# A change to a kernel

A Trainium2 kernel in raw Bass for eight cores. Each change is traced through the code before it is run; then its result is given, and at the end why.

## The inputs

From the reference program:

~~~python
D_MODEL = 1024
BATCH = 2
SEQ = 16384
DEPTH = 4
DEC_BATCH = 8
DEC_SEQ = 32
PAST_LEN = 4096
CHUNK = 64
D_MIX = D_MODEL
D_A = D_MIX // 2
N_A_HEADS = 4
A_HEAD_DIM = D_A // N_A_HEADS
GMLP_CHUNK = 128
D_B = D_MIX // 4
POOL_WINDOWS = (2, 4, 8, 16)
N_POOL_GROUPS = len(POOL_WINDOWS)
POOL_GROUP = D_B // N_POOL_GROUPS
POOL_HIST = max(POOL_WINDOWS) - 1
D_C = D_MIX - D_A - D_B
CONV_W = 3
CONV_HIST = CONV_W - 1
D_IN = 2 * D_A + D_B + 3 * D_C
D_FF = 11 * D_MODEL // 4
EPS = 1e-6
kernel_name = 'hybrid_stream_gmlp_pool_shortconv'
def setup_inputs(seed: int = 0) -> dict:
    key = jax.random.key(seed)
    ks = jax.random.split(key, 24)
    f32 = jnp.float32
    nrm = lambda k, s, sc: jax.random.normal(k, s, f32) * sc
    return {
        'x_prompt': nrm(ks[0], (BATCH, SEQ, D_MODEL), 1.0),
        'x_sample': nrm(ks[1], (DEC_BATCH, DEC_SEQ, D_MODEL), 1.0),
        'state_pool': nrm(ks[2], (DEPTH, DEC_BATCH, POOL_HIST, D_B), 1.0),
        'state_conv': nrm(ks[3], (DEPTH, DEC_BATCH, CONV_HIST, D_C), 1.0),
        'state_ffn_conv': nrm(ks[4], (DEPTH, DEC_BATCH, CONV_HIST, 2 * D_FF), 1.0),
        'norm1_g': 1.0 + nrm(ks[5], (DEPTH, D_MODEL), 0.02),
        'w_in': nrm(ks[6], (DEPTH, D_MODEL, D_IN), D_MODEL ** -0.5),
        'w_s': nrm(ks[7], (DEPTH, N_A_HEADS, GMLP_CHUNK, GMLP_CHUNK), 0.5 * GMLP_CHUNK ** -0.5),
        'b_s': 1.0 + nrm(ks[8], (DEPTH, N_A_HEADS, GMLP_CHUNK), 0.1),
        'w_pool': nrm(ks[9], (DEPTH, N_POOL_GROUPS, POOL_GROUP, POOL_GROUP), POOL_GROUP ** -0.5),
        'pool_scale': 1.0 + nrm(ks[10], (DEPTH, D_B), 0.1),
        'w_conv': nrm(ks[11], (DEPTH, CONV_W, D_C), CONV_W ** -0.5),
        'w_out': nrm(ks[12], (DEPTH, D_MIX, D_MODEL), D_MIX ** -0.5),
        'norm2_g': 1.0 + nrm(ks[13], (DEPTH, D_MODEL), 0.02),
        'w_up': nrm(ks[14], (DEPTH, D_MODEL, 2 * D_FF), D_MODEL ** -0.5),
        'w_fconv': nrm(ks[15], (DEPTH, CONV_W, 2 * D_FF), CONV_W ** -0.5),
        'b_fconv': nrm(ks[16], (DEPTH, 2 * D_FF), 0.02),
        'w_down': nrm(ks[17], (DEPTH, D_FF, D_MODEL), D_FF ** -0.5),
        'final_g': 1.0 + nrm(ks[18], (D_MODEL,), 0.02),
    }
~~~

## The kernel

This version passes the check below. Parts that the changes do not touch are left out, as marked.

~~~python
import numpy as np
import concourse.bass as bass
import concourse.mybir as mybir
from contextlib import ExitStack
from concourse.bass_utils import run_bass_kernel_spmd
F32 = mybir.dt.float32
BF16 = mybir.dt.bfloat16
F16 = mybir.dt.float16
ALU = mybir.AluOpType
AF = mybir.ActivationFunctionType
D = 1024
KC = 8
DEPTH = 4
DFF = 2816
NJ = 22
NCH = 44
# ... lines 17 to 20 left out
HALO = 384
GAP = 2
PX = 14
# ... lines 24 to 26 left out
NSLOT = 8
SLOT = KC * 256
# ... lines 29 to 45 left out
NCST = O_M01 + 2
class Tile:
    def __init__(self, idx, tok0, T, cut, last, out=None):
# ... lines 49 to 62 left out
        self.first = idx == 0
# ... lines 64 to 70 left out
    def n1(self, l):
        if self.first and l == 0:
# ... lines 73 to 85 left out
NBACK = 2
LEAD = NJ - NBACK
NSH = 5
DN_ORDER = [(m, gi) for gi in range(2) for m in range(2)] + [(m, gi) for m in range(2, NSH) for gi in range(2)] + \
    [(m, gi) for gi in range(2) for m in range(NSH, KC)]
OUT_KS = [0, 1, 2, 3, 6, 7, 4, 5]
# ... lines 92 to 98 stand in the diff
def seven(n):
    return n >= DEPTH and n % DEPTH < DEPTH - 1
def npos(n):
    return P_DN + (len(DN_SEVEN) if seven(n) else 2 * KC)
FIRST = [0]
for _n in range(5 * DEPTH):
# ... lines 105 to 111 stand in the diff
    mid = t.D[l] + half
    todo = [(j, [(a0, a1)], 0) for j in range(NFRONT)] + [(j, [(b0, b1)], 1) for j in range(NFRONT)]
    todo += [(j, [(a0, mid), (mid, b1)], 1) for j in range(NFRONT, LEAD)]
    todo += [(j, [(a0, a1)], 0) for j in range(LEAD, NJ)] + [(j, [(b0, b1)], 1) for j in range(LEAD, NJ)]
    out, at, had = [], 0, {}
    for p, (j, cols, ui) in enumerate(todo):
# ... lines 118 to 122 left out
        before = [had[s] for s in spots if s in had]
# ... lines 124 to 130 left out
        self.at = at
# ... lines 132 to 134 left out
class Line:
    def __init__(self, eng):
        self.eng = eng
        self.past = {}
        self.dma_start = eng.dma_start
    def wait_ge(self, sem, value):
        if self.past.get(sem.name, 0) < value:
            self.past[sem.name] = value
            self.eng.wait_ge(sem, value)
PE_SEMS = ["pin", "pv", "pu", "pmix", "pgate", "ppool", "pout", "pn", "pup", "pdn"]
ACT_SEMS = ["hist", "keep", "acc", "p", "seed", "vt", "vf", "u", "qc", "saved", "yp", "sq", "ln", "rs", "ev", "ups", "silu",
# ... lines 146 to 153 stand in the diff
        nc, counts = program(counts)
    return nc
def program(known):
    nc = bass.Bass("TRN2", target_bir_lowering=False)
    tiles = TILES
    TMAX = max(t.T for t in tiles)
# ... lines 160 to 162 left out
    def din(name, shape):
        return nc.dram_tensor(name, list(shape), F32, kind="ExternalInput").ap()
    def dout(name, shape):
        return nc.dram_tensor(name, list(shape), F32, kind="ExternalOutput").ap()
    xT = din("xT", [128, KC, NTOK + GAP + SAMP])
    cst_d = din("cst", [128, NCST])
# ... lines 169 to 181 left out
    w_dn_d = din("w_dn_r", [DEPTH, KC, 2, 128, BLK])
    seven_d = nc.dram_tensor("w_seven", [DEPTH - 1, KC // 2, 128, 7 * BLK], F16, kind="Internal").ap()
# ... lines 184 to 191 left out
    cst = sb("cst_t", [128, NCST], F32)
# ... lines 193 to 197 left out
    ring = sb("ring", [128, NSLOT, SLOT], BF16)
    xbuf = [sb("m_x0", [128, KC, TMAX], F32), sb("m_x1", [128, KC, T1], F32)]
# ... lines 200 to 208 left out
    fix = sb("fix", [128, DEPTH * NCH, 2], F32)
# ... lines 210 to 243 left out
    s_hid = cv.skip([128, NJ, TW], F16)
    s_f = [[cv.skip([128, 2, FW], F32) for _ in range(NF)] for _ in range(2)]
    s_end = cv.skip([128, 3, 448], F16)
    ub = (cv.top + 63) // 64 * 64
    cv.t = sb("union", [128, ub // 4], F32)
    u_b, vt, P, A1, A2, acc, Q, d_b = [cv.view(s) for s in (s_u, s_vt, s_P, s_A1, s_A2, s_acc, s_Q, s_d)]
    hid_t = cv.view(s_hid)
    first_sq = cv.view((s_hid[0], [128, KC, 512], BF16))
    end_t = cv.view(s_end)
# ... lines 253 to 259 stand in the diff
    nq = [cv.t[:, nqo + i * SQW:nqo + (i + 1) * SQW] for i in range(6)]
    ycf = ycat_t[:].rearrange("p a b -> p (a b)").bitcast(F32)
    yq = [ycf[:, i * SQW:(i + 1) * SQW] for i in range(7)]
    xflat = xbuf[1][:].rearrange("p a b -> p (a b)")
    ioff = [0]
    def ix(n, dt=F32):
# ... lines 266 to 281 left out
    ps = nc.alloc_psum_tensor("ps", [128, 8, 512], F32)
    def C(off, n=1):
        return cst[:, off:off + n]
    S = {}
    value = {}
    steps = {}
    def up(name, *step):
        value[name] = value.get(name, 0) + 1
        steps[(name,) + step] = value[name]
        return S[name], 1
    def up16(name, *step):
        value[name] = value.get(name, 0) + 16
        steps[(name,) + step] = value[name]
        return S[name], 16
    def at(name, *step):
        return S[name], known[(name,) + step] if known else 1
    def slot(n, pos):
        i = FIRST[n] + pos
        return ("fast%d" if seven(n) and pos >= P_DN else "ring%d") % (i % NSLOT), i
    def wview(n, pos):
        return (ring16 if pos >= P_DN else ring)[:, (FIRST[n] + pos) % NSLOT, :]
    def freed_by(n, pos):
        if pos < P_V:
            return "pin", n, 1, pos, 1
        if pos < P_U:
            return "pv", n, tiles[n // DEPTH].chunks(n % DEPTH)[-1][0] // 128
        if pos < P_GB:
            return "pu", n, 2 * (pos - P_U) + 1, 1
        if pos < P_OUT:
            return "pgate", n, 1, 1
        if pos < P_UP:
            return "pout", n, 1, 2 * (pos - P_OUT) + 1
        if pos < P_DN:
            pl = plan_of(tiles[n // DEPTH], n % DEPTH)
            return "pup", n, max(p for p, it in enumerate(pl) if it[0] == pos - P_UP), 1
        if seven(n):
            return ("pdn", n) + DN_SEVEN[pos - P_DN]
        return "pdn", n, 1, (pos - P_DN) // 2
    def w_source(n, pos):
# ... lines 321 to 329 left out
        if pos < P_DN:
            return w_up_d[l, pos - P_UP]
        if seven(n):
            c, q = DN_SEVEN[pos - P_DN]
            return seven_d[l, q][:, LEFT[c] * BLK:(LEFT[c] + 1) * BLK]
        return w_dn_d[l, (pos - P_DN) // 2, (pos - P_DN) % 2]
    def w_place(n, pos):
        return wview(n, pos)[:, 0:BLK] if pos >= P_DN else wview(n, pos)
    def sums(t, i):
        w = (t.T - t.D[0]) // 2
        if i < NPAIR - 1:
# ... lines 341 to 390 left out
    def dn_norm(n, gi):
        return ("n1", n + 1, gi) if n % DEPTH < DEPTH - 1 else ("nf", n // DEPTH, gi)
# ... lines 393 to 396 left out
    for t in tiles[:-1]:
        held[t.idx] = [("st%d" % (2 * t.idx % 4 + gi), 2 * t.idx + gi + 1) for gi in range(2)]
    def tensor_program(eng):
# ... lines 400 to 427 left out
        def h1_half(t, l, n, i, k):
            if t.first and l == 0 or i < 2:
                pe.wait_ge(*at("h", "n1", n, i, k))
        def mixer(t, l, n):
            T = t.T
            halves = t.halves(l)
            def project(gi, s_, j, steps_):
# ... lines 435 to 439 left out
                pe.wait_ge(*at(*slot(n, P_IN + s_)))
# ... lines 441 to 447 left out
            def v_chunk(t0, L):
# ... lines 449 to 451 left out
                for half in range(2):
                    pe.wait_ge(*at(*slot(n, P_V + half)))
                if t.first and l == 0:
# ... lines 455 to 481 left out
            for m in range(4):
                wv = wview(n, P_U + m // 2).rearrange("p (t k m) -> p t k m", t=2, k=KC)
                for gi, (c0, c1) in enumerate(halves):
                    b = take("u", n, m, gi)
                    bank_of["pu", n, m, gi] = b
                    pe.wait_ge(*at(*slot(n, P_U + m // 2)))
# ... lines 488 to 491 left out
            for gi, (q0, q1) in enumerate(halves):
                pieces = [(cs, max(cs, q0), min(cs + 128, q1)) for cs in range(q0 // 128 * 128, q1, 128)]
                banks = [take("ya", n, gi, hd) for hd in range(4)]
                pe.wait_ge(*at("prep", "bias"))
                o_ = l * BSW
                for hd in range(4):
# ... lines 498 to 500 left out
                    while i < len(pieces):
# ... lines 502 to 506 left out
                        elif a > cs or e_ < cs + 128:
# ... lines 508 to 522 left out
                pe.wait_ge(*at("prep", "mask"))
                for cs, a, e_ in pieces:
                    pe.wait_ge(*at("vt", n, cs // 128))
                for hd in range(4):
                    b = banks[hd]
                    for pi, (cs, a, e_) in enumerate(pieces):
# ... lines 529 to 537 left out
                for j in range(2):
                    b = take("yg", n, gi, j)
                    bank_of["pgate", n, gi, j] = b
                    pe.wait_ge(*at(*slot(n, P_GB)))
# ... lines 542 to 544 left out
                for j in range(2):
                    b = take("yp", n, gi, j)
                    bank_of["ppool", n, gi, j] = b
                    pe.wait_ge(*at("wp"))
# ... lines 549 to 553 left out
                for m in range(KC):
# ... lines 555 to 557 left out
                    pe.wait_ge(*at(*slot(n, P_OUT + m // 2)))
                    for i, k in enumerate(OUT_KS):
# ... lines 560 to 567 left out
        def ffn(t, l, n):
            lag = up_lag(t, l)
            done = 0
            for p, (j, cols, ui, fi, fh, _) in enumerate(plan_of(t, l)):
# ... lines 572 to 574 left out
                for t_ in range(2):
# ... lines 576 to 578 left out
                    for i, (a, e_) in enumerate(cols):
# ... lines 580 to 582 left out
                        pe.wait_ge(*at(*slot(n, P_UP + j)))
                        if a == 0:
                            if not t.first:
# ... lines 586 to 597 left out
            for p, (j, cols, ui, fi, fh, _) in enumerate(plan_of(t, l)):
# ... lines 599 to 605 left out
        def down(t, l, n, last_hid):
            opened = {}
            def part(m, gi, ka, kb):
# ... lines 609 to 613 left out
                for k in range(ka, kb):
                    wv = wview(n, P_DN + 2 * m + k % 2)
                    pe.wait_ge(*at(*slot(n, P_DN + 2 * m + k % 2)))
# ... lines 617 to 621 left out
            for g, (m, gi) in enumerate(DN_ORDER):
                if (m, gi) == (NSH + 1, 1):
                    ones(dn_norm(n, 0))
# ... lines 625 to 627 left out
                part(m, gi, LEAD if m < 2 else 0, NJ)
                if l == DEPTH - 1 and not t.last and g in (0, 2):
                    ones(("n1", n + 1, g // 2))
        def down_seven(t, l, n, last_hid):
            w = (t.T - t.D[l]) // 2
            where = {}
# ... lines 634 to 640 stand in the diff
                pe.wait_ge(*at(*slot(n, P_DN + DN_SEVEN.index((c, q)))))
                wv = wview(n, P_DN + DN_SEVEN.index((c, q)))
                if c == 2:
                    pe.wait_ge(*at("p1", n, q))
                if c == 3:
                    pe.wait_ge(*at("xpart" if q < 2 else "xd", n, q, 22))
                if c == 4:
                    pe.wait_ge(*at("xd" if q < 2 else "xpart", n, q, 22))
                for i in range(ia, ib):
                    if c == 1:
                        pe.wait_ge(*at("hid", n, last_hid[2 * i, 0]))
                    elif c == 2:
                        pe.wait_ge(*at("hid", n, last_hid[2 * i + 1, 0]))
                    elif c == 3:
                        pe.wait_ge(*at("hid", n, last_hid[2 * i + 1, 1]))
                    elif c == 5:
                        pe.wait_ge(*at("mixv" if i == NPAIR - 1 else "mixp", n, i, 1))
                    elif c == 6:
                        pe.wait_ge(*at("mixv", n, i, 2))
                    elif c == 7:
                        pe.wait_ge(*at("mixv" if i == NPAIR - 1 else "mixp", n, i, 3))
                    else:
                        pe.wait_ge(*at("mixv", n, i, 4))
                    if (c, q, i) == (5, 3, 5):
                        ones(dn_norm(n, 0))
                    mm = eng.matmul(ps[:, b, 0:w], wv[:, i * 128:(i + 1) * 128], right(t, c, i), start=c in (1, 5, 6, 7) and i == 0,
                                    stop=i == NPAIR - 1,
                                    skip_group_check=c in (2, 3, 4))
                if ib == NPAIR:
# ... lines 670 to 678 stand in the diff
            org[0] = t.base
            for l in range(DEPTH):
                mixer(t, l, t.idx * DEPTH + l)
                ffn(t, l, t.idx * DEPTH + l)
        ones(("nf", len(tiles) - 1, 1))
    def scalar_program(eng):
# ... lines 685 to 687 left out
        def square(nid, k, m=None):
            x = xbuf[tile_of(nid).idx % 2]
# ... lines 690 to 704 left out
            emptied[place] = ("add",) + nid + (k,) if k < KC - 2 else sum_step(nid)
            eng.activation(out=scratch(nid, si), in_=x[:, m, a:e_], func=AF.Square).then_inc(*up("sq", *nid, k))
        def root(nid):
            a, e_ = span(nid)
            act.wait_ge(*at("cst"))
# ... lines 710 to 714 left out
        def direct(nid, buf, off, step):
            x = xbuf[0]
            a, e_ = span(nid)
            for k in range(0, KC, step):
                if k == 0:
                    act.wait_ge(*at(*{0: ("xa",), 2: ("xc",), 1: ("xe",)}[nid[2]]))
                if k == 4 and nid[2] == 0:
                    act.wait_ge(*at("xb"))
                sq = eng.activation(out=buf[:, k, off:off + e_ - a], in_=x[:, k, a:e_], func=AF.Square)
            sq.then_inc(*up("dsa", *nid))
        def mixer(t, l, n):
# ... lines 726 to 728 left out
            if n:
                act.wait_ge(*at("pdn", n - 1, *((3, 3) if seven(n - 1) else (1, KC - 1))))
                if not t.first:
# ... lines 732 to 735 left out
            if not t.first:
                act.wait_ge(*at("keep", n - DEPTH))
# ... lines 738 to 743 left out
            def take_p(gi, j):
# ... lines 745 to 748 left out
                ins = eng.activation(out=P[:, j, 16 + c0:16 + e_], in_=ps[:, b, 0:e_ - c0], func=AF.Copy)
                if e_ < c1:
                    ins = eng.activation(out=P[:, j, 16 + PX + e_:16 + PX + c1], in_=ps[:, b, e_ - c0:c1 - c0], func=AF.Copy)
                ins.then_inc(*up("p", n, gi, j))
            def take_v(t0, L):
# ... lines 754 to 757 left out
                if t.last and L < 128:
                    if l:
                        act.wait_ge(*at("vst", l - 1))
# ... lines 761 to 811 left out
            for m in range(4):
                for gi, (c0, c1) in enumerate(halves):
# ... lines 814 to 816 left out
            for gi, (q0, q1) in enumerate(halves):
# ... lines 818 to 826 left out
        def ffn(t, l, n):
# ... lines 828 to 840 left out
            for p, (j, cols, ui, fi, fh, before) in enumerate(plan):
                np_, w = len(cols), cols[0][1] - cols[0][0]
                if p == 2 * NFRONT and not t.last:
                    act.wait_ge(*at("h", "n2", n, 1, KC - 1))
                    eng.activation(out=hhist[:, l, :, :], in_=h[:, :, T:T + 2], func=AF.Copy).then_inc(*up("keep", n))
# ... lines 846 to 871 left out
            for g, (m, gi) in enumerate(DN_ORDER):
                if (m, gi) == (NSH + 1, 1):
                    root(dn_norm(n, 0))
# ... lines 875 to 877 left out
                square(dn_norm(n, gi), m)
        def down_seven(t, l, n):
            w = (t.T - t.D[l]) // 2
            def first(q):
# ... lines 882 to 884 left out
            def summed(gi, k):
                m = SUM_ORDER[gi][k]
                act.wait_ge(*at("xd", n, m // 2, 10 * (m % 2 + 1) + gi + 1))
                square(dn_norm(n, gi), k, m)
            for q in range(2):
                first(q)
            for gi, k in ((0, 0), (1, 0), (0, 1), (1, 1), (1, 2), (0, 2), (1, 3), (0, 3)):
                summed(gi, k)
            for q in range(2, 4):
                act.wait_ge(*at("u2", n, q - 2))
                first(q)
# ... lines 896 to 898 left out
            root(dn_norm(n, 0))
            for k in range(5, KC):
                summed(1, k)
        eng.dma_start(out=xbuf[0][:, 4:8, 96:tiles[0].cin[0]], in_=xT[:, 4:8, 96:tiles[0].cin[0]]).then_inc(*up16("xb"))
# ... lines 903 to 910 left out
    def vector_program(eng):
        dve = Line(eng)
        def scale(nid, ka, kb):
            a, e_ = span(nid)
            t = tile_of(nid)
            x = xbuf[t.idx % 2]
            dve.wait_ge(*at("rs", *nid))
            for k in range(ka, kb):
                if nid == ("n1", 0, 1) and k == 0:
                    dve.wait_ge(*at("xe",))
                if nid == ("n1", 0, 2) and k == 0:
                    dve.wait_ge(*at("xc"))
# ... lines 923 to 932 left out
        def finish_sum(nid):
# ... lines 934 to 936 left out
            eng.tensor_tensor(out=pair, in0=pair, in1=last, op=ALU.add).then_inc(*up("pp", *nid))
            dve.wait_ge(*at("add", *nid, KC - 3))
            dve.wait_ge(*at("pp", *nid))
            eng.tensor_tensor(out=accb[:, acc_at[nid], 0:n], in0=total(nid), in1=pair, op=ALU.add).then_inc(*up("sumv", *nid))
        def masks():
# ... lines 942 to 947 left out
            eng.tensor_tensor(out=wsC[:], in0=wsCf[0:LC], in1=maskC[0:LC].rearrange("p (a b) -> p a b", a=1).broadcast_to([LC, nm, LC]),
                              op=ALU.mult).then_inc(*up("prep", "mask"))
            dve.wait_ge(*at("ie"))
            eng.tensor_copy(out=bsh, in_=bsf).then_inc(*up("prep", "b0"))
            dve.wait_ge(*at("prep", "b0"))
            eng.tensor_tensor(out=bsr, in0=bsf, in1=bsh, op=ALU.subtract).then_inc(*up("prep", "b1"))
            dve.wait_ge(*at("prep", "b1"))
            eng.tensor_scalar(out=bsf, in0=bsh, scalar1=C(O_M01), scalar2=None, op0=ALU.mult).then_inc(*up("prep", "b2"))
            dve.wait_ge(*at("prep", "b2"))
            eng.scalar_tensor_tensor(out=bs2[:], in0=bsr, scalar=C(O_M01 + 1), in1=bsf, op0=ALU.mult,
                                     op1=ALU.add).then_inc(*up("prep", "bias"))
        def sample_rows():
            wf = cst[:, O_WF:O_WF + DEPTH * NCH * 3].rearrange("p (c t) -> p c t", t=3)
            nn = DEPTH * NCH
            dve.wait_ge(*at("if"))
            eng.tensor_tensor(out=fix[:], in0=sffn, in1=wf[:, :, 0:1].broadcast_to([128, nn, 2]), op=ALU.mult).then_inc(*up("prep", "f0"))
            eng.tensor_tensor(out=ftmp, in0=sffn[:, :, 1:2], in1=wf[:, :, 1:2], op=ALU.mult).then_inc(*up("prep", "f1"))
            dve.wait_ge(*at("prep", "f1"))
            eng.tensor_tensor(out=fix[:, :, 0:1], in0=fix[:, :, 0:1], in1=ftmp, op=ALU.add).then_inc(*up("prep", "fix"))
        def mixer(t, l, n):
# ... lines 968 to 970 left out
            x = xbuf[t.idx % 2]
            def product(gi, j):
                c0, c1 = (Q0, t.cin[l]) if gi == 0 else (t.cin[l], T)
                dve.wait_ge(*at("acc", n, gi, j))
                dve.wait_ge(*at("pin", n, gi, 1, j))
                eng.tensor_tensor(out=Q[:, j, 2 + c0:2 + c1], in0=ps[:, bank_of["pin", n, gi, 1, j], 0:c1 - c0], in1=acc[:, j, c0:c1],
                                  op=ALU.mult).then_inc(*up("q", n, gi, j))
            lag = in_lag(t, l)
            for g in range(6):
                if g == lag:
                    for nid in late_norm(n):
                        scale(nid, 0, KC)
                if g in (2, 3):
                    product(0, g - 2)
            if n == 0:
# ... lines 986 to 993 stand in the diff
                wc = O_WCV + (l * 2 + j) * 3
                dve.wait_ge(*at("qc", n, j))
                if t.last:
                    dve.wait_ge(*at("seed", n, 1))
                eng.scalar_tensor_tensor(out=acc[:, j, M:T], in0=Q[:, j, 1 + M:1 + T], scalar=C(wc + 1), in1=acc[:, j, M:T], op0=ALU.mult,
                                         op1=ALU.add).then_inc(*up("conv", n, j, 0))
                dve.wait_ge(*at("conv", n, j, 0))
                eng.scalar_tensor_tensor(out=acc[:, j, M:T], in0=Q[:, j, M:T], scalar=C(wc), in1=acc[:, j, M:T], op0=ALU.mult,
                                         op1=ALU.add).then_inc(*up("conv", n, j, 1))
            dve.wait_ge(*at("saved", n, 0))
            dve.wait_ge(*at("conv", n, 1, 1))
            for j in range(2):
                for half in range(2):
# ... lines 1007 to 1009 left out
                    for (a, e_, o) in ([(M, s0, 0), (s0, T, PX)] if t.last else [(M, T, 0)]):
                        ins = eng.scalar_tensor_tensor(out=d_b[p0:p1, j, a:e_], in0=src[p0:p1, j, 16 + o + a:16 + o + e_],
                                                       scalar=cst[p0:p1, O_INVW + j:O_INVW + j + 1],
                                                       in1=P[p0:p1, j, 16 + o + a:16 + o + e_], op0=ALU.mult, op1=ALU.subtract)
                    if t.first:
                        a0 = 16 + HALO
                        ins.then_inc(*up("dif", n, j, half, 0))
                        dve.wait_ge(*at("dif", n, j, half, 0))
                        dve.wait_ge(*at("pool", n, 3))
                        eng.tensor_tensor(out=src[p0:p1, j, a0:a0 + 16], in0=src[p0:p1, j, a0:a0 + 16],
                                          in1=cst[p0:p1, O_INVC + 16 * j:O_INVC + 16 * j + 16],
                                          op=ALU.mult).then_inc(*up("dif", n, j, half, 1))
                        dve.wait_ge(*at("dif", n, j, half, 1))
                        ins = eng.tensor_tensor(out=d_b[p0:p1, j, HALO:HALO + 16], in0=src[p0:p1, j, a0:a0 + 16],
                                                in1=P[p0:p1, j, a0:a0 + 16], op=ALU.subtract)
                    ins.then_inc(*up("dif", n, j, half))
            for gi, (q0, q1) in enumerate(halves):
# ... lines 1027 to 1031 left out
                for j in range(2):
                    if t.last:
                        dve.wait_ge(*at("vst", l))
# ... lines 1035 to 1038 left out
                for m in range(KC):
# ... lines 1040 to 1043 left out
                    eng.tensor_tensor(out=x[:, m, q0:q1], in0=ps[:, bank_of["pout", n, gi, m], 0:q1 - q0], in1=x[:, m, q0:q1],
                                      op=ALU.add).then_inc(*up("xo", n, gi, m))
                finish_sum(("n2", n, gi))
        def ffn(t, l, n):
            x = xbuf[t.idx % 2]
            plan = plan_of(t, l)
            lag = up_lag(t, l)
            for p, (j, cols, ui, fi, fh, _) in enumerate(plan):
# ... lines 1052 to 1054 left out
                for t_ in range(2):
                    b, c = bank_of["pup", n, p, t_], t_ * NJ + j
                    wo = O_WF + (l * NCH + c) * 3
                    buf = fscr[t_][fi][:, fh:fh + np_, 0:w]
                    dve.wait_ge(*at("ev", n, p, t_))
                    eng.scalar_tensor_tensor(out=buf, in0=ps[:, b:b + np_, 1:w + 1], scalar=C(wo + 1), in1=buf, op0=ALU.mult,
                                             op1=ALU.add).then_inc(*up("tap", n, p, t_, 1))
# ... lines 1062 to 1070 stand in the diff
                        for i_ in range(i):
                            mix(t, n, i_)
                    mix(t, n, i)
            if seven(n):
# ... lines 1075 to 1080 stand in the diff
                    scale(dn_norm(n, 0), 0, KC)
# ... lines 1082 to 1087 stand in the diff
                    finish_sum(dn_norm(n, gi))
                    if gi == 0 and t.first and l < DEPTH - 1 and t.V[l + 1] < HALO:
                        a0 = t.V[l + 1]
                        eng.tensor_scalar(out=x[:, :, a0:HALO], in0=x[:, :, a0:HALO], scalar1=C(O_FLAG), scalar2=None,
                                          op0=ALU.mult).then_inc(*up("flag", n))
                        dve.wait_ge(*at("flag", n))
        def mix(t, n, i):
# ... lines 1095 to 1097 left out
            eng.tensor_tensor(out=t2, in0=b22, in1=t1, op=ALU.subtract).then_inc(*up("mixv", n, i, 2))
            dve.wait_ge(*at("mixv", n, i, 2))
            eng.tensor_tensor(out=t4, in0=b21, in1=t2, op=ALU.subtract).then_inc(*up("mixv", n, i, 4))
        def mix_all(t, n, i, p):
# ... lines 1102 to 1104 left out
            eng.tensor_tensor(out=t3, in0=b22, in1=t1, op=ALU.subtract).then_inc(*up("mixv", n, i, 3))
            dve.wait_ge(*at("mixv", n, i, 3))
            eng.tensor_tensor(out=t1, in0=t1, in1=b11, op=ALU.subtract).then_inc(*up("mixv", n, i, 1))
            dve.wait_ge(*at("mixv", n, i, 1))
            eng.tensor_tensor(out=t2, in0=b22, in1=t1, op=ALU.subtract).then_inc(*up("mixv", n, i, 2))
            dve.wait_ge(*at("mixv", n, i, 2))
            eng.tensor_tensor(out=t4, in0=b21, in1=t2, op=ALU.subtract).then_inc(*up("mixv", n, i, 4))
        def down_seven(t, l, n, x):
            w = (t.T - t.D[l]) // 2
            def grow(q, part, c, name="xd"):
# ... lines 1115 to 1121 left out
                eng.tensor_tensor(out=x[:, m, c0:c1], in0=ps[:, bank_of["pdn", n, c, q], 0:w], in1=x[:, m, c0:c1],
                                  op=ALU.add).then_inc(*up(name, n, q, part))
            def second(q):
# ... lines 1125 to 1128 left out
                eng.tensor_tensor(out=fscr[0][1][:, q % 2, 0:w], in0=ps[:, bank_of["pdn", n, 6, q], 0:w], in1=fscr[0][0][:, q % 2, 0:w],
                                  op=ALU.add).then_inc(*up("u2", n, q))
# ... lines 1131 to 1145 left out
            for q in range(2, 4):
                grow(q, 21, 4)
            finish_sum(dn_norm(n, 0))
            for q in range(2, 4):
                grow(q, 22, 5)
            scale(dn_norm(n, 0), 0, KC)
# ... lines 1152 to 1165 stand in the diff
        eng.memset(ones_b[:], 1.0).then_inc(*up("init", "ones"))
        nid = ("n1", 0, 0)
        a, e_ = span(nid)
        for k in range(1, KC, 2):
            dve.wait_ge(*at("xa" if k < 4 else "xb"))
            ins = eng.tensor_tensor(out=first_sq[:, k, 0:e_ - a], in0=xbuf[0][:, k, a:e_], in1=xbuf[0][:, k, a:e_], op=ALU.mult)
        ins.then_inc(*up("dsv", *nid))
        dve.wait_ge(*at("cst"))
# ... lines 1174 to 1180 left out
    def gpsimd_program(eng):
        pool = Line(eng)
        def load(i):
            if i >= len(WHERE):
                return
            n, pos = WHERE[i]
# ... lines 1187 to 1193 stand in the diff
        def add(nid, k):
            s = total(nid)
            if 1 <= k < KC - 2:
                pool.wait_ge(*at("sq", *nid, k))
                if k > 1:
                    pool.wait_ge(*at("add", *nid, k - 1))
                eng.tensor_tensor(out=s, in0=s, in1=scratch(nid, square_at[nid, k]), op=ALU.add).then_inc(*up("add", *nid, k))
        def mixer(t, l, n):
            F = t.F[l]
            W = 16 + t.T + t.px
            for s_ in range(3):
                refill(n, P_IN + s_)
# ... lines 1206 to 1209 left out
            eng.tensor_tensor(out=A1[:, :, F + 1:W], in0=P[:, :, F + 1:W], in1=P[:, :, F:W - 1], op=ALU.add).then_inc(*up("pool", n, 0))
            pool.wait_ge(*at("pool", n, 0))
            eng.tensor_tensor(out=A2[:, :, F + 3:W], in0=A1[:, :, F + 3:W], in1=A1[:, :, F + 1:W - 2], op=ALU.add).then_inc(*up("pool", n, 1))
            pool.wait_ge(*at("pool", n, 1))
            eng.tensor_tensor(out=A1[:, 1, F + 7:W], in0=A2[:, 1, F + 7:W], in1=A2[:, 1, F + 3:W - 4], op=ALU.add).then_inc(*up("pool", n, 2))
            pool.wait_ge(*at("pool", n, 2))
            eng.tensor_tensor(out=A2[:, 1, F + 15:W], in0=A1[:, 1, F + 15:W], in1=A1[:, 1, F + 7:W - 8], op=ALU.add).then_inc(*up("pool", n, 3))
            for pos in range(P_V, P_GB):
                refill(n, pos)
            for gi in range(2):
                if gi == 1:
                    refill(n, P_GB)
                for m in range(KC):
                    add(("n2", n, gi), m)
                    if gi == 1 and m % 2 == 1:
                        refill(n, P_OUT + m // 2)
        def ffn(t, l, n):
# ... lines 1227 to 1239 left out
            def mix(i):
                b11, b12, b21, b22 = parts(t, i)
                t2, t3, t4 = sums(t, i)
                if i == 0 and l == 0:
                    for st in held[t.idx - 1]:
                        pool.wait_ge(*at(*st))
                for p_ in range(len(plan)):
                    if plan[p_][0] in (2 * i, 2 * i + 1):
                        pool.wait_ge(*at("hid", n, p_))
                eng.tensor_tensor(out=t3, in0=b22, in1=b12, op=ALU.subtract).then_inc(*up("mixp", n, i, 3))
                pool.wait_ge(*at("mixp", n, i, 3))
# ... lines 1251 to 1259 stand in the diff
                        if p == 2 * NFRONT:
                            for i in range(NFRONT // 2):
                                mix(i)
                        elif p > 2 * NFRONT and plan[p - 1][0] % 2 and len(plan[p - 1][1]) == 2:
                            mix(plan[p - 1][0] // 2)
                if np_ == 2 and crossing:
                    nid, k = crossing.pop(0)
                    add(nid, k)
                    if k == KC - 1:
# ... lines 1269 to 1271 left out
                        eng.tensor_tensor(out=pair, in0=pair, in1=end, op=ALU.add).then_inc(*up("add", *nid, KC - 2))
                        pool.wait_ge(*at("add", *nid, KC - 2))
                        eng.tensor_tensor(out=accb[:, acc_at[nid], 0:w1], in0=total(nid), in1=pair, op=ALU.add).then_inc(*up("sump", *nid))
                if last and ui == 1:
                    a0 = t.T - SAMP - cols[-1][0]
                    for t_ in range(2):
                        buf = fscr[t_][fi][:, fh + np_ - 1, a0:a0 + 2]
                        pool.wait_ge(*at("prep", "fix"))
                        pool.wait_ge(*at("tap", n, p, t_))
                        eng.tensor_tensor(out=buf, in0=buf, in1=fix[:, l * NCH + t_ * NJ + j, :], op=ALU.add).then_inc(*up("fixed", n, p, t_))
                if ui == 1:
                    refill(n, P_UP + j)
            gate(len(plan) - 1)
            if seven(n):
                x = xbuf[t.idx % 2]
                def spread(q, part):
# ... lines 1288 to 1292 left out
                    eng.tensor_tensor(out=x[:, m, c0:c1], in0=x[:, m, c0:c1], in1=fscr[0][1][:, q % 2, 0:c1 - c0],
                                      op=ALU.add).then_inc(*up("xu", n, q, part))
                for q0 in (0, 2):
                    for q, part in ((q0, 22), (q0 + 1, 22), (q0, 12), (q0, 21), (q0 + 1, 12), (q0 + 1, 21)):
                        spread(q, part)
                    if q0 == 0:
                        for pos in range(12):
# ... lines 1300 to 1308 stand in the diff
                if gi == 1:
# ... lines 1310 to 1323 stand in the diff
        eng.dma_start(out=wpool[:], in_=wpool_d).then_inc(*up16("wp"))
        for i in range(5, NSLOT):
            load(i)
        for t in tiles:
            org[0] = t.base
            for l in range(DEPTH):
                mixer(t, l, t.idx * DEPTH + l)
                ffn(t, l, t.idx * DEPTH + l)
    def sync_program(eng):
        sp = Line(eng)
        def store(dst, src):
            i = nst[0] % 4
            nst[0] += 1
            eng.dma_start(out=dst, in_=src).then_inc(*up16("st%d" % i, nst[0]))
            return "st%d" % i, nst[0]
        def load_x(t):
            x = xbuf[t.idx % 2]
            for i, (c0, c1) in enumerate([(0, t.cin[0]), (t.cin[0], t.T)]):
                for st in held.get(t.idx - 2, []):
                    sp.wait_ge(*at(*st))
# ... lines 1344 to 1349 stand in the diff
            a, e_ = max(c0, HALO if t.first else 0), min(c1, t.nreal)
            o0 = t.tok0 + a - HALO
            step = 2 if t.last and gi == 1 else KC
            for k in range(0, KC, step):
                sp.wait_ge(*at("fin", "nf", t.idx, gi, k + step - 1))
                store(yT_d[:, k:k + step, o0:o0 + e_ - a], x[:, k:k + step, a:e_])
# ... lines 1356 to 1358 left out
        eng.dma_start(out=xbuf[0][:, 0:4, 96:ca], in_=xT[:, 0:4, 96:ca]).then_inc(*up16("xa"))
        eng.dma_start(out=cst[:], in_=cst_d).then_inc(*up16("cst"))
        eng.dma_start(out=xbuf[0][:, :, 0:96], in_=xT[:, :, 0:96]).then_inc(*up16("xc"))
        eng.dma_start(out=xbuf[0][:, :, ca:tiles[0].T], in_=xT[:, :, ca:tiles[0].T]).then_inc(*up16("xe",))
        for pos in (3, 4):
            sp.wait_ge(*at(*slot(0, pos)))
        for i_, (dst, src) in zip("abcdefgh", [
                (wsTf, wsT_d), (maskt, mask_d), (wsCf[0:LC], wsC_d), (maskC[0:LC], maskC_d), (bsf, bs2_d), (sffn, sffn_d),
                (pso[:, :, 1, :, :], spool_d), (qso[:, :, 1, :, :], sconv_d)]):
            eng.dma_start(out=dst, in_=src).then_inc(*up16("i" + i_))
        for t in tiles:
            for l in range(DEPTH):
                n = t.idx * DEPTH + l
                if l == 0 and t.idx:
# ... lines 1373 to 1391 stand in the diff
            save_y(t, 0)
        nlast = NLAY - 1
        sp.wait_ge(*at("saved", nlast, 1))
        eng.dma_start(out=o_pool, in_=pso[:]).then_inc(*up16("misc", 0))
        eng.dma_start(out=o_conv, in_=qso[:]).then_inc(*up16("misc", 1))
        sp.wait_ge(*at("ups", nlast, NCH - 1))
        eng.dma_start(out=o_ffn, in_=upst[:]).then_inc(*up16("misc", 2))
        save_y(tiles[-1], 1)
        for i in range(4):
            sp.wait_ge(S["st%d" % i], value["st%d" % i])
        sp.wait_ge(*at("misc", 2))
        sp.wait_ge(*at("vst", DEPTH - 1))
    turn = 0
    for n in range(NLAY):
# ... lines 1406 to 1409 left out
        seq += [dn_norm(n, 0), dn_norm(n, 1)]
# ... lines 1411 to 1413 left out
    with ExitStack() as es:
        for n_ in PE_SEMS + ACT_SEMS + DVE_SEMS + POOL_SEMS + DMA_SEMS:
            S[n_] = es.enter_context(nc.semaphore(n_))
# ... lines 1417 to 1438 left out
def prep_shared(inp):
# ... lines 1440 to 1454 left out
    sh["w_dn_r"] = np.ascontiguousarray(wd).reshape(DEPTH, KC, 2, 128, BLK)
# ... lines 1456 to 1478 left out
    wp = f("w_pool")
    wpb = np.zeros((128, DEPTH, 2, 128), np.float32)
    for j in range(2):
        for half in range(2):
            wpb[half * 64:(half + 1) * 64, :, j, half * 64:(half + 1) * 64] = wp[:, 2 * j + half].transpose(1, 0, 2)
# ... lines 1484 to 1509 left out
def run(inp):
# ... lines 1511 to 1516 left out
    sp = np.asarray(inp["state_pool"], np.float32)
# ... lines 1518 to 1522 left out
    for c in range(8):
# ... lines 1524 to 1531 left out
        m["cst"] = prep_cst(inp, i == 0)
        spool = np.zeros((128, DEPTH, 2, 16), np.float32)
        spool[:, :, :, 1:] = sp[:, c].reshape(DEPTH, 15, 2, 128).transpose(3, 0, 2, 1)
# ... lines 1535 to 1568 left out
~~~

## The check

Each version is built for the chip and then run in the instruction-level simulator with its race detector on. The run must end, and the outputs must be finite and agree with the reference within bounds. A version can fail by a data race, a semaphore race, a deadlock, NaN or inf, wrong values, a read of memory that it has not written, or a refusal by the build. The simulator fills memory that was never written with NaN and refuses most reads of bytes that still belong to an earlier tile. The race detector takes semaphore waits and drains, with what follows from them, as order. Queue order serves between TensorE's matmuls and transposes, except in the row-tile case below; on another engine it does not order a compute instruction's write after an earlier compute instruction's read, whatever the distance. It also counts as data races, when nothing orders them, two engines on one PSUM bank and 32-partition quadrant, reads included; two matmuls from different row tiles of one tiling mode into one bank and quadrant; and two Pool instructions in which different Q7 cores both read or both write the same 16 partitions, the cores being counted from each operand's start partition. A wait on an engine's compute instruction covers its earlier compute instructions. Most reads of SBUF or PSUM bytes last written under another tensor's name are refused, padding included.

## Change 1, to the kernel above

~~~diff
--- before.py
+++ after.py
@@ -92,7 +92,7 @@
 P_IN, P_V, P_U, P_GB, P_OUT, P_UP, P_DN = 0, 3, 5, 7, 8, 12, 34
 NPAIR = NJ // 2
 BLK = NPAIR * 128
-A11, A12, A22, S1, S2, S3, S4, A21 = range(8)
+A11, A12, A22, S1, S2, S3, S4 = range(7)
 LEFT = {1: A11, 2: A12, 3: S4, 4: A22, 5: S1, 6: S2, 7: S3}
 DN_SEVEN = [(1, 0), (1, 1), (5, 0), (5, 1), (6, 0), (6, 1), (2, 0), (7, 0), (2, 1), (7, 1), (3, 0), (4, 0), (3, 1), (4, 1),
             (1, 2), (1, 3), (6, 2), (6, 3), (2, 2), (7, 2), (2, 3), (7, 3), (4, 2), (4, 3), (5, 2), (5, 3), (3, 2), (3, 3)]
@@ -105,7 +105,7 @@
     FIRST.append(FIRST[-1] + npos(_n))
 WHERE = [(_n, _p) for _n in range(5 * DEPTH) for _p in range(npos(_n))]
 SUM_ORDER = {0: [0, 2, 1, 3, 4, 6, 5, 7], 1: [1, 3, 0, 2, 5, 7, 4, 6]}
-PREP = [(DEPTH // 4 + q // 7, q % 7 * 4, q // 4, q % 4) for q in range(4 * (DEPTH - 1))]
+BLEND_AT = {-1: (0, 1), 7: (2,), 11: (3,)}
 def plan_of(t, l):
     (a0, a1), (b0, b1) = t.outs(l)
     half = (t.T - t.D[l]) // 2
@@ -146,8 +146,8 @@
             "dsa", "p1"]
 DVE_SEMS = ["init", "dsv", "prep", "q", "conv", "dif", "ya", "yg", "xo", "xd", "pp", "sumv", "h", "tap", "fin", "flag", "mixv", "blend", "xpart", "u2"]
 POOL_SEMS = ["pool", "add", "sump", "hid", "fixed", "mixp", "xu"]
-DMA_SEMS = ["ring%d" % i for i in range(NSLOT)] + ["fast%d" % i for i in range(NSLOT)] + ["cst", "wp", "xa", "xb", "xc", "xe", "xl0", "xl1", "vst", "misc", "raw", "put"] + \
-    ["i" + c for c in "abcdefgh"] + ["st%d" % i for i in range(4)]
+DMA_SEMS = ["ring%d" % i for i in range(NSLOT)] + ["fast%d" % i for i in range(NSLOT)] + ["cst", "wp", "xa", "xb", "xc", "xe", "xl0", "xl1", "vst", "misc", "put0", "put1"] + \
+    ["i" + c for c in "abcdefgh"] + ["st%d" % i for i in range(4)] + ["kept%d" % i for i in range(4)]
 def build():
     counts = {}
     for _ in range(2):
@@ -253,7 +253,7 @@
     ring16 = ring[:].bitcast(F16)
     sums_t = [xb[:].rearrange("p a b -> p (a b)").bitcast(F16)[:, 0:3 * (NPAIR - 1) * 448].rearrange(
         "p (s i c) -> p s i c", s=3, i=NPAIR - 1) for xb in xbuf]
-    stage = xbuf[1][:].rearrange("p a b -> p (a b)").bitcast(F16)[:, 0:8 * BLK].rearrange("p (b c) -> p b c", b=8)
+    stage = xbuf[1][:].rearrange("p a b -> p (a b)").bitcast(F16)[:, 0:8 * BLK].rearrange("p (a b c) -> p a b c", a=2, b=4)
     org = [0]
     u_b, P, A1, A2, acc, Q, d_b, hid, ycat = [Cols(b_, org) for b_ in (u_b, P, A1, A2, acc, Q, d_b, hid_t, ycat_t)]
     fscr = [[cv.view(s) for s in row] for row in s_f]
@@ -634,7 +634,7 @@
             def product(c, q, ia, ib):
                 if ia == 0 and c in (1, 5, 6, 7):
                     where[c, q] = take(*{1: ("xd", n, q, 11), 5: ("xd", n, q, 12), 6: ("u2", n, q), 7: ("xd", n, q, 21)}[c])
-                elif c in (2, 3, 4):
+                elif ia == 0:
                     where[c, q] = where[{2: 1, 3: 5, 4: 7}[c], q]
                 b = where[c, q]
                 bank_of["pdn", n, c, q] = b
@@ -670,9 +670,12 @@
                     mm.then_inc(*up("pdn", n, c, q))
             for c, q in DN_SEVEN[:4]:
                 product(c, q, 0, NPAIR - 1)
-            for c, q in DN_SEVEN[:4]:
+            for c, q in DN_SEVEN[:2]:
                 product(c, q, NPAIR - 1, NPAIR)
-            for c, q in DN_SEVEN[4:]:
+            product(*DN_SEVEN[4], 0, NPAIR - 1)
+            for c, q in DN_SEVEN[2:5]:
+                product(c, q, NPAIR - 1, NPAIR)
+            for c, q in DN_SEVEN[5:]:
                 product(c, q, 0, NPAIR)
         direct(("n1", 0, 0), first_sq, 0)
         for t in tiles:
@@ -986,8 +989,6 @@
                 scale(("n1", 0, 2), 0, KC)
                 scale(("n1", 0, 1), 0, KC)
                 masks()
-            if n == 1:
-                sample_rows()
             for j in range(2):
                 product(1, j)
             for j in range(2):
@@ -1062,9 +1063,6 @@
                     dve.wait_ge(*at("tap", n, p, t_, 1))
                     eng.scalar_tensor_tensor(out=buf, in0=ps[:, b:b + np_, 0:w], scalar=C(wo), in1=buf, op0=ALU.mult,
                                              op1=ALU.add).then_inc(*up("tap", n, p, t_))
-                for k, (l_, p_, lw, q) in enumerate(PREP):
-                    if t.first and (l, p) == (l_, p_ + 3):
-                        blend(k)
                 if seven(n) and p >= 2 * NFRONT + 3 and p % 2 and p < len(plan) - 1:
                     i = (p - 3 - NFRONT) // 2
                     if i == NFRONT // 2:
@@ -1075,6 +1073,12 @@
                 mix_all(t, n, NPAIR - 1, len(plan) - 1)
                 down_seven(t, l, n, x)
                 return
+            sums_too = t.first and l < DEPTH - 1
+            if sums_too:
+                if l == 0:
+                    sample_rows()
+                for q in BLEND_AT[-1]:
+                    blend(l, q)
             for g, (m, gi) in enumerate(DN_ORDER):
                 c0, c1 = dn_cols(n, gi)
                 if (m, gi) == (NSH + 1, 1):
@@ -1082,6 +1086,9 @@
                 dve.wait_ge(*at("pdn", n, gi, m))
                 eng.tensor_tensor(out=x[:, m, c0:c1], in0=ps[:, bank_of["pdn", n, gi, m], 0:c1 - c0], in1=x[:, m, c0:c1],
                                   op=ALU.add).then_inc(*up("xd", n, gi, m))
+                if sums_too:
+                    for q in BLEND_AT.get(g, ()):
+                        blend(l, q)
                 if l == DEPTH - 1 and not t.last and g in (0, 2):
                     scale(("n1", n + 1, g // 2), 0, KC)
                 if m == KC - 1:
@@ -1152,14 +1159,19 @@
             for q in range(2, 4):
                 grow(q, 12, 3)
             finish_sum(dn_norm(n, 1))
-        def blend(k):
-            dve.wait_ge(*at("raw", k))
-            eng.tensor_tensor(out=stage[:, S1], in0=stage[:, A21], in1=stage[:, A22], op=ALU.add).then_inc(*up("blend", k, 1))
-            eng.tensor_tensor(out=stage[:, S3], in0=stage[:, A11], in1=stage[:, A21], op=ALU.subtract).then_inc(*up("blend", k, 3))
-            dve.wait_ge(*at("blend", k, 1))
-            eng.tensor_tensor(out=stage[:, S2], in0=stage[:, S1], in1=stage[:, A11], op=ALU.subtract).then_inc(*up("blend", k, 2))
-            dve.wait_ge(*at("blend", k, 2))
-            eng.tensor_tensor(out=stage[:, S4], in0=stage[:, A12], in1=stage[:, S2], op=ALU.subtract).then_inc(*up("blend", k, 4))
+        def blend(n, q):
+            for pos in range(P_DN + 4 * q, P_DN + 4 * q + 4):
+                dve.wait_ge(*at(*slot(n, pos)))
+            if n or q > 1:
+                dve.wait_ge(*at("put%d" % (q % 2), *divmod(4 * n + q - 2, 4)))
+            a11, a12, a21, a22 = [w_place(n, P_DN + 4 * q + b) for b in range(4)]
+            s1, s2, s3, s4 = [stage[:, q % 2, b] for b in range(4)]
+            eng.tensor_tensor(out=s1, in0=a21, in1=a22, op=ALU.add).then_inc(*up("blend", n, q, 1))
+            eng.tensor_tensor(out=s3, in0=a11, in1=a21, op=ALU.subtract).then_inc(*up("blend", n, q, 3))
+            dve.wait_ge(*at("blend", n, q, 1))
+            eng.tensor_tensor(out=s2, in0=s1, in1=a11, op=ALU.subtract).then_inc(*up("blend", n, q, 2))
+            dve.wait_ge(*at("blend", n, q, 2))
+            eng.tensor_tensor(out=s4, in0=a12, in1=s2, op=ALU.subtract).then_inc(*up("blend", n, q, 4))
         eng.memset(phist[:], 0.0)
         eng.memset(qhist[:], 0.0)
         eng.memset(hhist[:], 0.0).then_inc(*up("init", "hist"))
@@ -1187,7 +1199,11 @@
             if seven(n) and pos >= P_DN:
                 return
             if i >= NSLOT:
-                pool.wait_ge(*at(*freed_by(*WHERE[i - NSLOT])))
+                n_, pos_ = WHERE[i - NSLOT]
+                pool.wait_ge(*at(*freed_by(n_, pos_)))
+                if n_ < DEPTH - 1 and pos_ >= P_DN:
+                    pool.wait_ge(*at("blend", n_, (pos_ - P_DN) // 4, 4))
+                    pool.wait_ge(*at("kept%d" % ((pos_ - P_DN) // 4), n_))
             eng.dma_start(out=w_place(n, pos), in_=w_source(n, pos)).then_inc(*up16(*slot(n, pos)))
         def refill(n, pos):
             load(FIRST[n] + pos + NSLOT)
@@ -1251,9 +1267,6 @@
                 eng.tensor_tensor(out=b12, in0=b12, in1=b11, op=ALU.subtract).then_inc(*up("mixp", n, i, 1))
             for p, (j, cols, ui, fi, fh, _) in enumerate(plan):
                 np_, w = len(cols), cols[0][1] - cols[0][0]
-                for k, (l_, p_, lw, q) in enumerate(PREP):
-                    if t.first and (l, p) == (l_, p_):
-                        fetch(k, lw, q)
                 if p:
                     gate(p - 1)
                     if seven(n):
@@ -1300,9 +1313,15 @@
                             refill(n, P_DN + pos)
                         for gi, k in ((0, 0), (1, 0), (0, 1), (1, 1), (1, 2), (0, 2), (1, 3), (0, 3)):
                             add(dn_norm(n, gi), k)
-                for gi, k in ((0, 4), (0, 5), (0, 6), (0, 7), (1, 4), (1, 5), (1, 6), (1, 7)):
-                    add(dn_norm(n, gi), k)
-                for pos in range(12, len(DN_SEVEN)):
+                add(dn_norm(n, 0), 4)
+                for pos in range(12, 22):
+                    refill(n, P_DN + pos)
+                add(dn_norm(n, 0), 5)
+                for pos in range(22, 26):
+                    refill(n, P_DN + pos)
+                for k in (4, 5):
+                    add(dn_norm(n, 1), k)
+                for pos in range(26, len(DN_SEVEN)):
                     refill(n, P_DN + pos)
                 return
             for g, (m, gi) in enumerate(DN_ORDER):
@@ -1310,14 +1329,6 @@
                     refill(n, P_DN + 2 * m)
                     refill(n, P_DN + 2 * m + 1)
                 add(dn_norm(n, gi), m)
-        def fetch(k, lw, q):
-            if k:
-                pool.wait_ge(*at("put", k - 1))
-            else:
-                pool.wait_ge(*at("prep", "fix"))
-            for b, m, par in ((A11, 2 * q, 0), (A12, 2 * q, 1), (A21, 2 * q + 1, 0), (A22, 2 * q + 1, 1)):
-                ins = eng.dma_start(out=stage[:, b], in_=w_dn_d[lw, m, par])
-                ins.then_inc(*up16("raw", k))
         pool.wait_ge(*at("xa"))
         for i in range(5):
             load(i)
@@ -1344,6 +1355,14 @@
                 if t.idx > 1:
                     sp.wait_ge(*at("pdn", (t.idx - 1) * DEPTH + DEPTH - 2, 3, 3))
                 eng.dma_start(out=x[:, :, c0:c1], in_=xT[:, :, t.tok0 + c0:t.tok0 + c1]).then_inc(*up16("xl%d" % i, t.idx))
+        def keep(n, q):
+            for b, pos in ((A11, 0), (A12, 1), (A22, 3)):
+                sp.wait_ge(*at(*slot(n, P_DN + 4 * q + pos)))
+                eng.dma_start(out=seven_d[n, q][:, b * BLK:(b + 1) * BLK], in_=w_place(n, P_DN + 4 * q + pos)).then_inc(*up16("kept%d" % q, n))
+        def put(n, q):
+            sp.wait_ge(*at("blend", n, q, 4))
+            sp.wait_ge(*at("blend", n, q, 3))
+            eng.dma_start(out=seven_d[n, q][:, S1 * BLK:], in_=stage[:, q % 2].rearrange("p b c -> p (b c)")).then_inc(*up16("put%d" % (q % 2), n, q))
         def save_y(t, gi):
             x = xbuf[t.idx % 2]
             c0, c1 = t.outs(DEPTH - 1)[gi]
@@ -1373,19 +1392,25 @@
                     save_y(tiles[t.idx - 1], 1)
                 if l == DEPTH - 1 and not t.last:
                     if t.first:
-                        sp.wait_ge(*at("put", len(PREP) - 1))
+                        for q in (2, 3):
+                            sp.wait_ge(*at("put%d" % (q % 2), DEPTH - 2, q))
                     load_x(tiles[t.idx + 1])
                 if t.last:
                     sp.wait_ge(*at("vf", n))
                     eng.dma_start(out=o_v[:, l, :], in_=vf[t.T - t.chunks(l)[-1][0] - SAMP:t.T - t.chunks(l)[-1][0], :]).then_inc(
                         *up16("vst", l))
-                for k, (l_, p_, lw, q) in enumerate(PREP):
-                    if t.first and l_ == l:
-                        sp.wait_ge(*at("blend", k, 3))
-                        sp.wait_ge(*at("blend", k, 4))
-                        eng.dma_start(out=seven_d[lw, q], in_=stage[:, 0:7].rearrange("p b c -> p (b c)")).then_inc(*up16("put", k))
+                if t.first and l < DEPTH - 1:
+                    keep(n, 0)
+                    keep(n, 1)
+                    put(n, 0)
+                    put(n, 1)
+                    for q in (2, 3):
+                        keep(n, q)
+                        put(n, q)
                 if seven(n):
-                    sp.wait_ge(*at("put", len(PREP) - 1))
+                    for q in range(4):
+                        sp.wait_ge(*at("put%d" % (q % 2), l, q))
+                        sp.wait_ge(*at("kept%d" % q, l))
                     for pos in range(P_DN, npos(n)):
                         sp.wait_ge(*at(*freed_by(*WHERE[FIRST[n] + pos - NSLOT])))
                         eng.dma_start(out=w_place(n, pos), in_=w_source(n, pos)).then_inc(*up16(*slot(n, pos)))
~~~

### Trace

1. The hunks, in order:
   - Constants: A21 leaves the block list, so S1..S4 become 3..6. BLEND_AT replaces PREP.
   - Semaphores: "raw" and "put" go; put0, put1 and kept0..3 come.
   - `stage`: xbuf[1] becomes two halves of four blocks.
   - PE `product`/`down_seven`: (6,0) opens before (5,0) and (5,1) close.
   - DVE: `sample_rows` moves from n==1 to the end of the n==0 ffn plan; `blend` reads the ring.
   - Pool: `load` gains waits, the seven tail is reordered, `fetch` goes.
   - SP: `keep` and `put` are added, and the waits before `load_x` and the seven loads change.

2. Layout. `w_source` gives `w_dn_d[l, (pos - P_DN) // 2, (pos - P_DN) % 2]`. Offset 4q is m=2q parity 0, then 2q/1, 2q+1/0, 2q+1/1. Those are the old A11, A12, A21, A22. `keep` stores offsets 0, 1, 3 at blocks 0, 1, 2. `put` writes `S1 * BLK:` = columns 3·1408 to 7·1408, four blocks, and a half of `stage` holds s1..s4 in that order. LEFT never names A21. The ring view and `seven_d` are both F16, so the SP copy has no cast. The formulas match the removed ones. The stage total is unchanged at 8·1408·2 = 22528 bytes.

3. Do the keys and counts of `put` agree? put0 gets (0,0)=16, (0,2)=32, (1,0)=48. `blend(0,2)` waits divmod(0,4)=(0,0); `blend(1,0)` waits divmod(2,4)=(0,2); `blend(1,1)` waits put1 at (0,3). The first two blends use separate halves and need none. Each put on one semaphore follows a blend that waited for its predecessor, so two are never in flight on one semaphore. The stage half is rewritten only after its DMA read.

4. kept: three DMAs add 16 each, so the last step is 48(n+1), and every waiter asks for that full count. Can layer n+1 increments mix in? `keep(n+1,q)` waits on ring loads that Pool issues after `pool.wait_ge(*at("kept%d" ...` for layer n. They cannot.

5. Ring reuse. DVE and SP now read ring slots. `load` for i waits `freed_by` of i-8 (the PE), then blend(n_,q,4), which covers the earlier blend instructions, then kept. Slot offset 2 is not read by SP. So all three readers are closed before the overwrite, and the ring semaphore cannot move past a pending SP or DVE wait.

6. Deadlock in down for n=0..2. Blends 0 and 1 need offsets 0..7, exactly eight slots, refilled during the up phase by `refill(n, P_UP + j)` for j=14..21, which depends only on pup. DN_ORDER is g0 (0,0), (1,0), g2 (0,1), (1,1), (2,0), g5 (2,1), (3,0), g7 (3,1), (4,0), g9 (4,1), (5,0), g11 (6,0), (7,0), (5,1), g14 (6,1), (7,1). Blend 2 after g=7 needs offsets 8..11, refilled at g=2 and 3, needing pdn of m=0,1, blend 0 and kept0: all earlier. Blend 3 after g=11 needs 12..15, refilled at g=5 and 7, needing blend 1 and kept1: earlier. At g=9 the refill needs blend 2 (done after g=7) and kept2. SP does keep 0, keep 1, put 0, put 1, keep 2, so nothing there waits on a later item. At g=14 the refill needs blend 3 and kept3; keep 3 sits behind put 2, which needs blend 2. Pool adds between refills wait on squares of the same or earlier g. The PE at g=11 uses offsets 12, 13, in reach after blend 1. No cycle appears.

7. Moved `sample_rows`. The stage overlays the xbuf[1] bytes from which startup data come. The removed fetch waited `at("prep", "fix")`; the new blend does not. A write after an earlier read on DVE needs a wait. The f0 and f1 reads of sffn are covered by the wait on "f1". The last instruction reads `ftmp` and is unwaited when `blend(0,0)` writes s1 (stage bytes 0..2815) and s3 (5632..8447). From s2 on, the wait on blend 1 covers it. Is ftmp in those ranges? The allocation lines are left out. The startup DMA list begins with wsTf and maskt; if they are allocated first, 16·128 + 128 floats fill bytes 0..8703, and ftmp would lie past s3. This stays open, without a printed line showing a clash. The masks reads of other staged data are covered by DVE's later waits on its own conv and tap steps. Semaphore "prep" keeps its order of increments.

8. Blend dataflow: s2 waits step 1, s4 waits step 2, and a12, a11, a21, a22 were waited by slot. `put` waits steps 4 and 3. All operands are SBUF and 16-bit, starting at partition 0; legal for DVE.

9. Removed waits on SP. `load_x` of tile 1 now waits (2,2) and (2,3), the last of both put chains, hence every stage read. A seven load waits put and kept for all four q of its own layer, and so every DRAM byte of `seven_d[l]` it reads.

10. PE: `elif ia == 0` leaves only c in 2, 3, 4 there; second parts reuse `where`. (6,0) runs i=0..9, then (5,0), (5,1) and (6,0) run i=10. Takes keep their order, pdn increments keep theirs, and the groups lie in separate banks. The early (6,0) waits mixv(n,i,2) for i<10, which DVE issues without waiting on down products. The bank take itself is left out, but its fifth place in the order is unchanged.

11. Pool seven tail. Adds at k=6, 7 are dropped; `1 <= k < KC - 2` made them no-ops. Refills 12..19 return at once since the target is seven. 20, 21 wait pdn (2,3), (7,3). add(0,5) then follows, before the refills waiting (4,2), (4,3), (5,2), (5,3). The PE needs sumv of group 0 inside (5,3) at i=5, and finish_sum needs add(0,5), which depends only on (7,3) and a square. This closes. Group 1 adds 4, 5 take m=5, 7, part 22, from pdn (5,2), (5,3), already awaited. The refills for (3,2), (3,3) come last.

12. Weighing: every traced handoff has its wait. The riskiest new access is DVE's first stage write after `sample_rows`, dependent on a layout not printed; the ring overwrite is closed by the blend and kept waits in `load`. Semaphores grow by four. The forecast is a pass, with a data race as the main alternative.

Verdict before the run: it passes the check (chance of passing: 80 in 100).

### Result

The version passed the check. It also gave the right result on a Trainium2 chip.

## Why change 1 passed

A near version failed with a data race:

~~~text
RaceCondition: Single-core race (core 0)
WRITE(m_x1) without proper synchronization with prior op WRITE(m_x1) that updates if to 16, but this WRITE only waited on if >= 0. The prior op is SDMA packets on HWDGE queue of SP (qSPDynamicHW) engines 0,1,2,3,4,5,6,7,8,9,10,11,12,13,14,15 (#9 on engine 0).
Prior Instruction I-57126 :  SP DMACopy out=[dt.float32@m_x1_set+4860:[[7168, 128], [1, 352]]] in=[dt.float32@sffn_set:[[352, 128], [1, 352]]] queue=qSPDynamicHW mode=Copy oob_is_err=True cce_op=AluOpType.bypass single_packet=False ant_dge_precooked=True  update:S[if]+=16
[cut]
~~~

From that version to this one (the hunks that bear on the fault; 6 others are left out):

~~~diff
--- before.py
+++ after.py
@@ -990,6 +990,4 @@
                 scale(("n1", 0, 1), 0, KC)
                 masks()
-            if n == 1:
-                sample_rows()
             for j in range(2):
                 product(1, j)
@@ -1078,4 +1076,6 @@
             sums_too = t.first and l < DEPTH - 1
             if sums_too:
+                if l == 0:
+                    sample_rows()
                 for q in BLEND_AT[-1]:
                     blend(l, q)
~~~

The weakest place is DVE's first writes to `stage`, which lies in `xbuf[1]` over startup data. The message puts sffn at float 4860 of m_x1, 352 floats long: bytes 19440 to 20847. The half that `blend(0, 1)` writes has s3 at bytes 16896 to 19711 and s4 at 19712 to 22527, so both overlap the sffn DMA's destination.

In the near version `sample_rows` still stood under `if n == 1:`, after the blends of n = 0. No DVE wait on `if` preceded them, hence "only waited on if >= 0". The message is cut before the second instruction; it is likely the s3 write of `blend(0, 1)`, the first to overlap.

The version that passed calls `sample_rows()` under `if l == 0:` before `blend(l, q)`. Its `dve.wait_ge(*at("if"))` orders the DMA before every blend write, and its wait on `f1` retires both sffn reads. Before the change, `fetch` waited `at("prep", "fix")` for its first load.

The deciding rule is the checker's: between a DMA and a DVE write, only semaphore waits and drains, with what follows from them, count as order. The Trainium skill's DMA page agrees that landed data is shown by the full completion count.

The trace in hindsight. Step 1 is false in one point: A21 stood last in the old block list, so S1..S4 were already 3 to 6 and do not become so by its removal; nothing later rests on it. Step 7 came nearest to the fault: it saw that the new blend lacks the removed "prep", "fix" wait and that the moved `sample_rows` stands in front of it. It tested only earlier reads, those of sffn, ftmp and the data of `masks`, against the stage writes. It did not name the DMA write of sffn, which `at("if")` orders, so the real risk is closed only in part.

Steps 7, 10 and 11 touch left-out lines: the allocations, the bank `take`, and part of `grow`. ftmp's address is still not printed; the pass shows that the checker found no clash with s1 or s3 of `blend(0, 0)`. The message settles sffn's place: clear of that first half, which ends at byte 11263.

To carry over. When scratch shares bytes with startup data loaded by DMA and its first writer is moved earlier, check that this writer's engine has waited for each such DMA to land, as well as for the reads of that data.
